# A change to a kernel

A Trainium2 kernel in raw Bass. Each change is traced through the code before it is run; then its result is given, and at the end why.

## The inputs

From the reference program:

~~~python
D_MODEL = 1024
BATCH = 1
SEQ = 256
DEPTH = 2
CTX_LEN = 256
GRID_W = 64
N_MIXERS = 2
N_LAYERS_A = (DEPTH + 1) // 2
N_LAYERS_B = DEPTH // 2
BRANCH_WIDTH = D_MODEL
DA_HEAD_DIM = 64
DA_HEADS = BRANCH_WIDTH // (2 * DA_HEAD_DIM)
DA_QK_WIDTH = DA_HEADS * 2 * DA_HEAD_DIM
DA_IN_WIDTH = 2 * DA_QK_WIDTH + 2 * BRANCH_WIDTH
GQ_HEAD_DIM = 128
GQ_HEADS = BRANCH_WIDTH // GQ_HEAD_DIM
GQ_KV_HEADS = 2
GQ_Q_WIDTH = GQ_HEADS * GQ_HEAD_DIM
GQ_KV_WIDTH = GQ_KV_HEADS * GQ_HEAD_DIM
GQ_IN_WIDTH = GQ_Q_WIDTH + 2 * GQ_KV_WIDTH + BRANCH_WIDTH
ROPE_THETA = 10000.0
Q_BLOCK = 128
NORM_EPS = 1e-6
DEPTH_2 = 1
CHUNK = 64
HEAD_DIM = 64
MIX_WIDTH = D_MODEL
A_WIDTH = MIX_WIDTH // 2
B_WIDTH = MIX_WIDTH - A_WIDTH
A_HEADS = A_WIDTH // HEAD_DIM
B_HEADS = B_WIDTH // HEAD_DIM
KV_LATENT = 128
IDX_HEADS = 4
IDX_DIM = 32
TOPK_MAX = 256
NUM_BUCKETS = 32
MAX_DISTANCE = 128
ROPE_BASE = 10000.0
RMS_EPS = 1e-6
GN_EPS = 1e-5
IN_WIDTH = sum(IN_SIZES)
_drawn_inputs = setup_inputs
def setup_inputs(seed=0):
    out = dict(first_inputs(seed))
    for name, value in second_inputs(seed + 1).items():
        if name != "x":
            out[name + "_2"] = value
    return out
def setup_inputs(seed=0):
    import zlib
    import numpy as np
    out = dict(_drawn_inputs(seed))
    spreads = {}
    factors = {'b_qk_g': 3.729,
     'q_norm_w_2': 8.0,
     'k_norm_w_2': 8.0,
     'kv_norm_w_2': 8.0,
     'rel_bias_2': 14.674,
     'ret_gn_w_2': 103.063,
     'ret_gn_b_2': 93.225,
     'norm2_w_2': 13.773}
    for name, (base, spread) in spreads.items():
        noise = np.random.default_rng([zlib.crc32(name.encode()), seed]).standard_normal(out[name].shape)
        drawn = base * np.exp(spread * noise) if base else spread * noise
        out[name] = __import__('jax').numpy.asarray(drawn.astype(out[name].dtype))
    for name, factor in factors.items():
        out[name] = (out[name] * factor).astype(out[name].dtype)
    return out
~~~

## The kernel

This version passes the check below. Parts that the changes do not touch are left out, as marked.

~~~python
import math
from contextlib import ExitStack
import concourse.bass as bass
from concourse import mybir
F32 = mybir.dt.float32
F32R = mybir.dt.float32r
ALU = mybir.AluOpType
ACTF = mybir.ActivationFunctionType
AX_X = mybir.AxisListType.X
P = 128
D = 1024
KT = D // P
XT = 2
NT = 4
COLS = 512
HALF_KT = 4
# ... lines 17 to 30 left out
FIRST, SECOND = range(HALF_KT), range(HALF_KT, KT)
class Sequence:
    def __init__(self, moved):
        self.moved, self.count, self.last = moved, {}, None
    def note(self, ins, sem):
        self.count[sem.name] = self.count.get(sem.name, 0) + 1
        self.last = (sem, self.count[sem.name])
    def freed(self, ins, name):
        self.last = self.moved(name)
ADA0_ORDER = [0, 2, 1, 3]
BESIDE_IN0 = {(0, 3): ("ada0g", 0), (1, 1): ("ada0g", 1)}
BESIDE_IN0.update({(2 + c, 1 if c < 3 else 0): ("ada1", c) for c in range(4)})
# ... lines 43 to 48 stand in the diff
    plan = []
    for c in range(8):
        plan += both("in0", c)
        for t in range(NT):
            if (c, t) in BESIDE_IN0:
                plan += both(*BESIDE_IN0[(c, t)])
    for stage, chunks in (("out0", 2), ("in1", 5), ("out1", 2), ("in2", 6), ("out2", 2)):
# ... lines 56 to 66 left out
def gemm_tiles(stage, chunk):
    if stage.startswith("ada"):
        return [0]
    if stage == "out0":
        return [0, 1, 2, 3] if chunk else TILES0
    if stage == "in0" or (stage, chunk) == ("in1", 2):
        return [0, 1, 2, 3]
    return [0, 1]
# ... lines 75 to 80 left out
def banks_plan():
    order = {b: [] for b in range(8)}
    place = {}
    def put(name, bank):
        place[name] = (bank, len(order[bank]))
# ... lines 86 to 90 left out
    def units(stage, chunks):
        for c in chunks:
            for t in gemm_tiles(stage, c):
                gemm_unit(stage, c, t)
    def norm(stage, ks=range(KT)):
        for k in ks:
            put((stage, k), 2 + k % 4)
# ... lines 98 to 105 left out
    norm("norm0", range(HALF_KT))
# ... lines 107 to 109 left out
    norm("norm0", range(HALF_KT, KT))
# ... lines 111 to 138 left out
    units("out0", range(2))
    norm("norm1")
    units("in1", range(3))
    for k in range(KT):
        put(("norm1c", k), 4 + k % 2)
    for c in range(3):
        for t in gemm_tiles("in1", c):
# ... lines 146 to 153 left out
    units("in1", range(3, 5))
    to_feature("turn_o1", range(XT))
    units("out1", range(2))
    put(("bias",), 6)
    norm("norm2")
# ... lines 159 to 199 left out
def block_kernel(nc, a, out):
# ... lines 201 to 203 left out
    half_no = {key: g for g, key in enumerate(halves)}
    place = banks_plan()
    ctx = ExitStack()
    with ctx:
# ... lines 208 to 211 left out
        xs = sb("xs", [P, NT, D])
# ... lines 213 to 225 left out
        sc = sb("sc", [P, 8, COLS])
# ... lines 227 to 234 left out
        mod = sb("mod", [P, 2, 2, KT, 2])
# ... lines 236 to 245 left out
        ss = sb("ss", [P, 256])
# ... lines 247 to 254 left out
        xn = zbuf
# ... lines 256 to 286 left out
        psum = ctx.enter_context(nc.psum_tensor("psum", [P, 8, COLS], F32))
# ... lines 288 to 294 left out
        s_v, s_a, s_g = sem("vector_seq"), sem("scalar_seq"), sem("pool_seq")
# ... lines 296 to 300 left out
        s_xn, s_h, s_act = sem("xn_ready"), sem("act_hi_ready"), sem("act_ready")
# ... lines 302 to 304 left out
        s_powin, s_powout = sem("mean_ready"), sem("rstd_ready")
# ... lines 306 to 327 left out
        ss_norm = {("norm0", t): t for t in range(NT)}
        ss_norm.update({("norm1", t): 4 + t for t in range(NT)})
        ss_norm.update({("norm2", t): 8 + t for t in range(XT)})
        ss_norm.update({("norm3", t): 10 + t for t in range(XT)})
# ... lines 332 to 372 left out
        for g, (stage, c, h) in enumerate(halves):
# ... lines 374 to 376 left out
            elif h == 0:
                firsts += 1
                released[g] = (s_wused, firsts)
            else:
                key = (stage, c, 1) if stage == "gu" else (stage, c, gemm_tiles(stage, c)[-1])
# ... lines 382 to 384 left out
        for n, (stage, c, h) in enumerate(loads):
# ... lines 386 to 388 left out
        for n, (stage, c, h) in enumerate(loads):
            if not stage.startswith("ada"):
                emptied[n] = released[half_no[(stage, c, h)]]
            elif h == 0:
# ... lines 393 to 398 left out
        for stage, count in (("norm0", 8), ("turn_o0", 8), ("norm1", 8), ("norm1c", 8), ("turn_o1", 4), ("norm2", 8),
# ... lines 400 to 402 left out
        xn_base = {"norm0": 0, "norm2": 4, "norm3": 6}
        norm_tiles = {"norm0": range(NT), "norm1": range(XT), "norm1c": range(XT, NT), "norm2": range(XT), "norm3": range(XT)}
        def residual_pows(l, tiles):
            order = []
            for i in range(len(tiles) + 2):
                if i >= 2:
                    order.append(((f"norm{l + 1}", tiles[i - 2]), 1))
                if i < len(tiles):
                    order.append(((f"post{l}", tiles[i]), 1))
            return order
# ... lines 413 to 421 stand in the diff
                           + [(("gn", t), 8) for t in range(XT)] + [(("norm3", t), 1) for t in range(XT)]):
            pow_at[key] = (len(pows), n, width)
            pows.append((n, width))
            n += width
# ... lines 426 to 430 left out
        def _(sp):
# ... lines 432 to 443 left out
            for t in range(XT):
                load(xs[:, t, :], a["x"][0, t * P:(t + 1) * P, :], s_xin)
# ... lines 446 to 454 left out
            for c in ADA0_ORDER:
# ... lines 456 to 460 left out
                elif c == ADA0_ORDER[2]:
# ... lines 462 to 488 left out
            for t in range(XT):
                sp.wait_ge(s_outr, 2 * (t + 1))
                sp.dma_start(out[0, t * P:(t + 1) * P, :], xs[:, t, :]).then_inc(s_store, 16)
# ... lines 492 to 494 left out
        def bank_free(name):
            return free[place[name][0]]
# ... lines 497 to 504 left out
        def features1(stage, k):
            return sc[:, 4 + k % 4, 0:XT * P] if stage == "norm1" else v_flat[:, 2048 + XT * P * (k % 4):2048 + XT * P * (k % 4 + 1)]
        def query_rstd(p):
            t, h = divmod(p, HEADS)
            n0 = pow_at[("qk1", h // 4, t)][1] + h % 4
# ... lines 510 to 514 left out
        def last_unit(stage):
            c = GEMM_CHUNKS[stage] - 1
            return (stage, c, gemm_tiles(stage, c)[-1])
        NORM_COLS = {"norm2": C_N1, "norm3": C_N2}
        h_base, n = {}, 0
        for stage, count in (("norm0", 8), ("turn_o0", 8), ("norm1", 8), ("norm1c", 8), ("turn_o1", 4), ("norm2", 8),
                             ("turn_o2", 4), ("norm3", 8), ("hidden", 2 * FFN_STEPS)):
            h_base[stage] = n
            n += count
        act_base = {"norm0": 0, "norm1": 8, "norm1c": 16}
        act_of = {"in0": "norm0", "out0": "turn_o0", "in1": "norm1", "out1": "turn_o1", "in2": "norm2",
                  "out2": "turn_o2", "gu": "norm3"}
        tok_base = {"turn_o0": 0, "turn_o1": NT, "turn_o2": NT + XT}
        before_act = {"norm0": None, "turn_o0": "in0", "norm1": "out0", "turn_o1": "in1", "norm2": "out1",
                      "turn_o2": "in2", "norm3": "out2"}
        rot_units = ([("turn0", c, t) for c in range(4) for t in range(NT)]
                     + [("turn1", c, t) for c in range(3) for t in gemm_tiles("in1", c)]
                     + [("turn_qb", t) for t in range(XT)]
                     + [("turn_kb", t) for t in range(XT)])
        rot_no = {name: n for n, name in enumerate(rot_units)}
# ... lines 535 to 542 stand in the diff
        sq_no = {name: n for n, name in enumerate(sq_order)}
        @block.tensor
        def _(pe):
            def begin(name):
                b, n = place[name]
# ... lines 548 to 550 left out
            def act_ready(stage, c, t, k):
                src = act_of[stage]
                if (stage, c, t, k) == ("in1", 2, XT, 0):
                    pe.wait_ge(s_act, act_base["norm1c"] + KT)
# ... lines 555 to 559 left out
                elif src in NORM_COLS:
                    if t == 0:
                        pe.wait_ge(*moved((src, k)))
                elif k % HALF_KT == 0:
                    pe.wait_ge(*moved((src, t, k // HALF_KT)))
            def gemm_unit(stage, c, t, ks=range(KT)):
                name = (stage, c, t)
                o = psum[:, place[name][0], :] if ks[0] else begin(name)
                g0 = half_no[(stage, c, 0)]
                n = half_width(halves[g0])
                for k in ks:
# ... lines 571 to 578 left out
                    mm = pe.matmul(o[:, 0:n], x_lo, hi[:, kk, :], start=False, stop=(k == KT - 1))
                    if k == HALF_KT - 1 and t == (gemm_tiles(stage, c)[-1] if stage != "gu" else XT - 1):
                        mm.then_inc(s_wused, 1)
                    elif k == KT - 1:
                        mm.then_inc(bank_full(name), 1)
            def ada_half(stage, c, h):
# ... lines 585 to 599 left out
                elif stage != "ada0":
                    mm.then_inc(s_adaused, 1)
            def mod_columns(l, c):
                rows = mod_rows(l, c)
                pe.wait_ge(*moved((f"ada{l}", c, 0)))
                name = (f"mod{l}", c)
# ... lines 606 to 617 left out
            def norm(stage, ks=range(KT)):
                tiles = norm_tiles[stage]
                if stage in ("norm1", "norm1c"):
                    pe.wait_ge(s_xn1, tiles[-1] + 1)
                else:
                    pe.wait_ge(s_xn, xn_base[stage] + len(tiles))
                for k in ks:
                    o = begin((stage, k))
                    for t in tiles:
                        mm = pe.transpose(o[:, tile_cols(t - tiles[0])], xn[:, t, k * P:(k + 1) * P], ident[:])
                    mm.then_inc(bank_full((stage, k)), 1)
# ... lines 629 to 661 left out
            norm("norm0", range(HALF_KT))
            gemm_unit("in0", 0, 0, ks=FIRST)
            ada0(1)
            gemm_unit("in0", 0, 1, ks=FIRST)
            gemm_unit("in0", 0, 2, ks=FIRST)
            ada0(3)
            mod_columns(0, 1)
            norm("norm0", range(4, 6))
            mod_columns(0, 3)
            gemm_unit("in0", 0, 3, ks=FIRST)
            norm("norm0", range(6, KT))
# ... lines 673 to 680 left out
            units = [(c, t) for c in range(6) for t in range(NT)]
            for n, (c, t) in enumerate(units):
                gemm_unit("in0", c, t, ks=range(KT) if c else SECOND)
                if 2 <= n < 2 + 4 * NT:
                    turn(("turn0", *units[n - 2]))
# ... lines 686 to 731 left out
            gemm_unit("out0", 1, 2, FIRST)
            gemm_unit("out0", 1, 3, FIRST)
            gemm_unit("out0", 1, 2, SECOND)
            norm("norm1", FIRST)
            gemm_unit("out0", 1, 3, SECOND)
            norm("norm1", SECOND)
            units = [(c, t) for c in range(3) for t in gemm_tiles("in1", c)]
            for n in range(len(units) + 2):
                if n < len(units):
                    gemm_unit("in1", *units[n])
                if n >= 2:
                    turn(("turn1", *units[n - 2]), 4 if units[n - 2][0] < 2 else 2)
# ... lines 744 to 751 stand in the diff
                pe.wait_ge(*moved(("turn1", c, t)))
            def scores1(p):
                t, h = divmod(p, HEADS)
                o = begin(("s1", p))
# ... lines 756 to 768 left out
            gemm_unit("in1", *z_units1[0], ks=FIRST)
            for p in range(XT * HEADS):
                pe.wait_ge(*moved(("s1", p)))
                turn_probs(("t1", p), sc[:, p % 2, :], NT)
                if p and p % 2 == 0:
                    gemm_unit("in1", *z_units1[p // 4], ks=(FIRST, SECOND)[(p // 2) % 2])
# ... lines 775 to 785 left out
            norm("norm2")
# ... lines 787 to 823 left out
            gemm_unit("in2", 4, 0, FIRST)
            turn(("turn_kb", 0))
            gemm_unit("in2", 4, 0, SECOND)
# ... lines 827 to 957 left out
        def _(act):
            seq = Sequence(moved)
            done_halves = [0]
            def split_through(g):
                while done_halves[0] <= min(g, len(halves) - 1):
                    n = done_halves[0]
                    at, size = load_no[halves[n]], half_size(halves[n])
                    act.wait_ge(landed[at % RAW], landed_at[at])
                    if n >= RING:
                        act.wait_ge(*released[n - RING])
                    seq.note(act.activation(w_hi[:, n % RING, 0:size], raw[:, at % RAW, 0:size],
                                             ACTF.Copy).then_inc(s_whi, 1), s_whi)
                    done_halves[0] += 1
# ... lines 971 to 979 left out
            def square_sum(name, src, dst_junk, accum=None):
                act.wait_ge(*seq.last)
                if accum is None:
                    ins = act.activation(dst_junk, src, ACTF.Square)
                else:
                    ins = act.activation(dst_junk, src, ACTF.Square, accum_out=accum)
                assert seq.count.get(s_sq.name, 0) == sq_no[name], name
                seq.note(ins.then_inc(s_sq, 1), s_sq)
            def norm_modulated(stage, l, k0=0, k1=KT):
                for k in range(k0, k1 + 2):
                    if k in (0, HALF_KT) and k < k1:
                        act.wait_ge(s_mod, 2 * l + 1 + k // HALF_KT)
                    if k < k1:
# ... lines 993 to 996 left out
                        seq.note(act.activation(sc[:, 4 + k % 4, r], psum[:, place[(stage, k)][0], r], ACTF.Identity,
                                                scale=mod[:, l, 0, k, 0:1], bias=mod[:, l, 1, k, 0:1]).then_inc(s_modx, 1), s_modx)
                    if k == 2 and before_act[stage]:
                        act.wait_ge(*finished(last_unit(before_act[stage])))
                    if k >= k0 + 2:
                        act.wait_ge(*moved((stage, k - 2)))
                        seq.note(act.activation(act_hi[:, k - 2, :], sc[:, 4 + (k - 2) % 4, :], ACTF.Copy).then_inc(s_h, 1), s_h)
            def norm(stage):
                act.wait_ge(*finished(last_unit(before_act[stage])))
                c0, r = NORM_COLS[stage], slice(0, XT * P)
                for k in range(KT):
                    act.wait_ge(*finished((stage, k)))
                    seq.note(act.activation(act_hi[:, k, r], psum[:, place[(stage, k)][0], r], ACTF.Identity,
                                            scale=cols[:, c0 + k:c0 + k + 1], bias=zero[:]).then_inc(s_h, 1), s_h)
            def to_feature(stage, tiles, parts=(0, 1)):
                for t in tiles:
                    act.wait_ge(*finished(features_used(stage, t)))
                    for h in parts:
# ... lines 1015 to 1021 left out
                        seq.note(ins.then_inc(s_h, 1), s_h)
            def move(dst, name, n=COLS, scale=1.0, wait_for=None):
# ... lines 1024 to 1029 left out
                seq.freed(act.activation(dst, src, ACTF.Copy, scale=scale).then_inc(bank_free(name), 1), name)
# ... lines 1031 to 1033 left out
            for t in range(XT):
                act.dma_start(xs[:, XT + t, :], a["ctx"][0, t * P:(t + 1) * P, :]).then_inc(s_xin, 16)
# ... lines 1036 to 1038 left out
            for t in range(NT):
                square_sum(("norm0", t), xs[:, t, :], sc[:, 2 * (t % 2):2 * (t % 2) + 2, :].rearrange("p a n -> p (a n)"),
                           ss[:, t:t + 1])
# ... lines 1042 to 1044 left out
            split_through(0)
            move(mod_rows(0, 2), ("ada0", 2, 0))
            norm_modulated("norm0", 0, 0, HALF_KT)
            split_through(1)
            move(mod_rows(0, 1), ("ada0", 1, 0))
            move(mod_rows(0, 3), ("ada0", 3, 0))
            norm_modulated("norm0", 0, HALF_KT, KT)
            split_through(2)
# ... lines 1053 to 1070 left out
            def exp0(p):
# ... lines 1072 to 1076 left out
                for s in range(2):
                    b = place[("s0", p, s)][0]
                    seq.freed(act.activation(sc[:, 2 * (p % 2) + s, 0:n], psum[:, b, 0:n], ACTF.Exp,
                                                 bias=nmax[:, p % 2, s:s + 1], accum_out=rsum[:, p % 2, s:s + 1]).then_inc(bank_free(("s0", p, s)), 1), ("s0", p, s))
            def out0(p):
# ... lines 1082 to 1086 left out
                seq.note(act.activation(vecs[:], psum[:, place[("pv0", p)][0], 0:P], ACTF.Square, scale=r,
                                        accum_out=ss[:, n0:n0 + 1]).then_inc(s_hsq, 1), s_hsq)
                move(qT[:, h, tile_cols(t)], ("pv0", p), n=P, scale=r)
            def beside0(p):
                c, t, ks = BESIDE_ATTENTION0[p]
                if ks[-1] == KT - 1:
# ... lines 1093 to 1100 left out
            for p in range(NT * HEADS):
# ... lines 1102 to 1108 left out
                if p in SPLITS_BESIDE0:
                    split_through(done_halves[0])
# ... lines 1111 to 1115 left out
            def out_unit(stage, c, t):
# ... lines 1117 to 1123 left out
                ins = act.activation(zbuf[:, NT - 1, 0:COLS] if c else sc[:, 7, :], ps, ACTF.Square, accum_out=ss[:, n0 + c:n0 + c + 1])
                if c == 0:
                    seq.freed(ins.then_inc(bank_free(name), 1), name)
                else:
                    seq.note(ins.then_inc(s_psq, 1), s_psq)
            def unit_out0(c, t):
                out_unit("out0", c, t)
                if (c, t) == (0, 2):
# ... lines 1132 to 1140 stand in the diff
                n0 = pow_at[("norm1", t)][1]
                act.activation(xn[:, t, :], xs[:, t, :], ACTF.Copy, scale=rstd[:, n0:n0 + 1]).then_inc(s_xn1, 1)
            def modulated1(stage, k):
                s, last = (0, ("out0", 1, 1)) if stage == "norm1" else (1, ("out0", 1, 3))
                act.wait_ge(s_mod, 3 + k // HALF_KT)
                act.wait_ge(*finished(last))
                act.wait_ge(*finished((stage, k)))
                ps = psum[:, place[(stage, k)][0], 0:XT * P]
# ... lines 1149 to 1154 stand in the diff
                          .then_inc(bank_free((stage, k)), 1), (stage, k))
            out_unit("out0", 1, 0)
            norm_square("norm1", 0, 0)
            out_unit("out0", 1, 1)
            normed1(0)
            norm_square("norm1", 1, 1)
            normed1(1)
            split_through(half_no[("in1", 0, 0)] + 1)
            out_unit("out0", 1, 2)
            for k in FIRST:
                modulated1("norm1", k)
# ... lines 1166 to 1176 stand in the diff
                _, c, t = name
                if c < 2:
                    move(qT[:, 4 * c:4 * c + 4, tile_cols(t)], name, scale=float(P) ** -0.5)
                else:
                    move(kT[:, 0:2, tile_cols(t)], name, n=256)
            def unit1(c, t):
                n = unit_no[(c, t)]
                if n >= 2:
                    move_turned1(("turn1", *units1[n - 2]))
# ... lines 1186 to 1188 left out
                if n >= 2:
                    act.wait_ge(s_powin, pow_at[("qk1", *units1[n - 2])][0] + 1)
                if c == 2:
                    seq.note(act.activation(vbuf[:, t, 0:256], ps[:, 256:512], ACTF.Copy).then_inc(s_a, 1), s_a)
                w = 4 if c < 2 else 2
                square_sum(("qk1", c, t), ps[:, 0:w * P], sc[:, 5 + n % 2, 0:w * P])
# ... lines 1195 to 1203 stand in the diff
                move_turned1(("turn1", *u))
            def exp1(p):
                act.wait_ge(s_mx, NT * HEADS + p + 1)
                if p >= 2:
                    act.wait_ge(*finished(("t1", p - 2)))
                b = place[("s1", p)][0]
                seq.freed(act.activation(sc[:, p % 2, :], psum[:, b, :], ACTF.Exp, scale=query_rstd(p), bias=nmax[:, p % 2, 0:1],
                                             accum_out=rsum[:, p % 2, 0:1]).then_inc(bank_free(("s1", p)), 1), ("s1", p))
            exp1(0)
            z_units1 = [(c, t) for c in (3, 4) for t in range(XT)]
            for p in range(XT * HEADS):
# ... lines 1215 to 1222 left out
                if p == 6:
                    split_through(z_first1 + 3)
                if p == 8:
                    split_through(z_first1 + 4)
            split_through(half_no[("out1", 0, 0)] + 1)
# ... lines 1228 to 1230 left out
            norm_square("norm2", 0, NT)
            split_through(half_no[("in2", 0, 0)] + 1)
            norm_square("norm2", 1, NT + 1)
            norm("norm2")
            split_through(half_no[("in2", 0, 0)] + 2)
            def split():
                split_through(done_halves[0])
            def small_parts(t):
# ... lines 1239 to 1245 left out
                square_sum(("lat", t), ps[:, 0:P], vecs[:], ss[:, ss_lat + t:ss_lat + t + 1])
            def queries(t):
                name = ("in2", 1, t)
                act.wait_ge(*finished(name))
                square_sum(("qa", t), psum[:, place[name][0], :], sc[:, 5 + t, :])
                move(qa_tok[:, t, :], name)
            def latent_parts(t):
# ... lines 1253 to 1258 left out
                seq.freed(act.activation(ikT[:, tile_cols(t)], tp[:, 2 * P:3 * P], ACTF.Copy).then_inc(bank_free(nm), 1), nm)
            def index_relus(t):
                for i in range(4):
                    nm = ("idx", t, i)
                    act.wait_ge(*finished(nm))
                    seq.freed(act.activation(relus[:, t, i, :], psum[:, place[nm][0], 0:256], ACTF.Relu,
                                             scale=32.0 ** -0.5).then_inc(bank_free(nm), 1), nm)
            def key_squares(t):
                nm = ("latent", t)
                act.wait_ge(*finished(nm))
                square_sum(("ka", t), psum[:, place[nm][0], 0:64], vecs[:, 0:64], ss[:, ss_ka + t:ss_ka + t + 1])
# ... lines 1270 to 1305 left out
            for p in range(4):
# ... lines 1307 to 1311 left out
                elif p == 3:
# ... lines 1313 to 1346 left out
            def hidden_hi(j):
                for t in range(XT):
                    act.wait_ge(*finished(("turn_h", j, t)))
                    if j >= 2:
                        act.wait_ge(*released[half_no[("down", j - 2, 0)]])
                    ps = psum[:, 6 + t, 0:256].rearrange("p (k n) -> p k n", k=2)
                    k = 2 * (j % 2)
                    seq.note(act.activation(act_hi[:, k:k + 2, tile_cols(XT + t)], ps, ACTF.Copy).then_inc(s_h, 1), s_h)
# ... lines 1355 to 1392 left out
        def _(dve):
            seq = Sequence(moved)
            done_halves = [0]
            def split_through(g):
                while done_halves[0] <= min(g, len(halves) - 1):
                    n = done_halves[0]
                    r = slice(0, half_size(halves[n]))
                    dve.wait_ge(s_whi, n + 1)
                    at = load_no[halves[n]] % RAW
                    seq.note(dve.tensor_tensor(w_lo[:, at, r], raw[:, at, r],
                                                w_hi[:, n % RING, r].bitcast(F32), ALU.subtract).then_inc(s_wlo, 1), s_wlo)
                    done_halves[0] += 1
# ... lines 1405 to 1413 left out
            def free_bank(name):
                dve.wait_ge(*seq.last)
                seq.freed(dve.tensor_copy(ss[0:1, 255:256], psum[0:1, place[name][0], 0:1]).then_inc(bank_free(name), 1), name)
            def mean_power(key, sums, width, scale, eps=EPS):
                i, n, w = pow_at[key]
                assert i == seq.count.get(s_powin.name, 0) and w == width, key
                seq.note(dve.tensor_scalar(ms[:, n:n + w], sums, scale, eps, ALU.mult, ALU.add).then_inc(s_powin, 1), s_powin)
# ... lines 1421 to 1426 left out
            def norm_in(stage):
# ... lines 1428 to 1432 left out
                for t in tiles:
                    assert seq.count.get(s_xn.name, 0) == xn_base[stage] + t
                    seq.note(dve.tensor_scalar(xn[:, t, :], xs[:, t, :], rs((stage, t)), None, ALU.mult).then_inc(s_xn, 1), s_xn)
            def norm_lo_modulated(stage, l, k0=0, k1=KT):
                for k in range(k0, k1 + 2):
                    if k < k1:
                        dve.wait_ge(s_modx, act_base[stage] + k + 1)
                        r = slice(XT * P, NT * P)
                        seq.freed(dve.tensor_scalar(sc[:, 4 + k % 4, r], psum[:, place[(stage, k)][0], r], mod[:, l, 0, k, 1:2],
                                                    mod[:, l, 1, k, 1:2], ALU.mult, ALU.add).then_inc(bank_free((stage, k)), 1), (stage, k))
                    if k >= k0 + 2:
                        dve.wait_ge(s_h, h_base[stage] + k - 1)
                        seq.note(dve.tensor_tensor(act_lo[:, k - 2, :], sc[:, 4 + (k - 2) % 4, :], act_hi[:, k - 2, :].bitcast(F32),
                                                    ALU.subtract).then_inc(s_act, 1), s_act)
            def norm_lo(stage):
                c0, r = NORM_COLS[stage], slice(0, XT * P)
                for k in range(KT):
                    dve.wait_ge(s_h, h_base[stage] + k + 1)
                    seq.freed(dve.scalar_tensor_tensor(out=act_lo[:, k, r], in0=psum[:, place[(stage, k)][0], r],
                                                       scalar=cols[:, c0 + k:c0 + k + 1], in1=act_hi[:, k, r].bitcast(F32),
                                                       op0=ALU.mult, op1=ALU.subtract).then_inc(bank_free((stage, k)), 1), (stage, k))
            def to_feature(stage, tiles, parts=(0, 1)):
                for t in tiles:
                    dve.wait_ge(*finished(features_used(stage, t)))
                    for h in parts:
                        name = (stage, t, h)
                        dve.wait_ge(s_h, h_base[stage] + 2 * feature_no(stage, t) + h + 1)
# ... lines 1460 to 1462 left out
                        if stage == "turn_o0":
                            ins = dve.scalar_tensor_tensor(out=lo, in0=ps, scalar=cols[:, C_SUB:C_SUB + 1], in1=hi,
                                                           op0=ALU.mult, op1=ALU.subtract)
                        else:
                            ins = dve.tensor_tensor(lo, ps, hi, ALU.subtract)
                        seq.freed(ins.then_inc(bank_free(name), 1), name)
            def rope(src, table, heads, half, dst, src_name=None, on_done=None):
# ... lines 1470 to 1482 left out
                ins = dve.tensor_tensor(tb[:, :, 1, :], x[:, :, 0, :], sins[1], ALU.mult)
                if src_name:
                    seq.freed(ins.then_inc(bank_free(src_name), 1), src_name)
# ... lines 1486 to 1489 left out
                seq.note(dve.tensor_tensor(o[:, :, 1, :], ta[:, :, 1, :], tb[:, :, 1, :], ALU.add).then_inc(s_rot, 1), s_rot)
# ... lines 1491 to 1496 left out
            seq.note(dve.scalar_tensor_tensor(out=silu_t[:, 1, :], in0=silu_t[:, 1, :], scalar=1.0,
                                               in1=silu_t[:, 0, :], op0=ALU.add, op1=ALU.mult).then_inc(s_v, 1), s_v)
# ... lines 1499 to 1502 left out
            seq.freed(dve.tensor_copy(cols[:, 0:N_COLS], psum[:, place[("cols",)][0], 0:N_COLS]).then_inc(bank_free(("cols",)), 1), ("cols",))
# ... lines 1504 to 1515 left out
            seq.note(dve.tensor_reduce(lam_s[:, 0:2], prod, AX_X, ALU.add).then_inc(s_lamin, 1), s_lamin)
            def mod_sums(l, c):
# ... lines 1518 to 1524 left out
                seq.freed(dve.tensor_tensor(mod[:, l, 1 - w, r], ps, b, ALU.add).then_inc(bank_free(nm), 1), nm)
                if w:
# ... lines 1527 to 1529 left out
                    seq.note(dve.scalar_tensor_tensor(out=mod[:, l, 0, r], in0=mod[:, l, 0, r], scalar=1.0, in1=g,
                                                       op0=ALU.add, op1=ALU.mult).then_inc(s_mod, 1), s_mod)
# ... lines 1532 to 1568 left out
            def comb0(p):
# ... lines 1570 to 1581 left out
                seq.note(dve.scalar_tensor_tensor(out=sc[:, 4 + p % 2, 0:n], in0=sc[:, 2 * (p % 2) + 1, 0:n],
                                                   scalar=r[:, 2:3], in1=sc[:, 2 * (p % 2), 0:n],
                                                   op0=ALU.mult, op1=ALU.add).then_inc(s_comb, 1), s_comb)
            def gate_z(dst, name):
                dve.wait_ge(s_tanh, n_tanh[0] + 1)
                n_tanh[0] += 1
                seq.freed(dve.scalar_tensor_tensor(out=dst, in0=dst, scalar=1.0, in1=psum[:, place[name][0], :],
                                                       op0=ALU.add, op1=ALU.mult).then_inc(bank_free(name), 1), name)
            n_tanh = [0]
            def sub_mean(t):
                dve.wait_ge(s_hsq, STEPS0.index((t, HEADS - 1)) + 1)
                n0 = 32 + 8 * t
                mean_power(("sub", t), ss[:, n0:n0 + 8], 8, 1.0 / P)
# ... lines 1595 to 1603 left out
            def beside0(p):
                c, t, ks = BESIDE_ATTENTION0[p]
                if ks[-1] == KT - 1:
# ... lines 1607 to 1610 left out
            for p in range(NT * HEADS):
# ... lines 1612 to 1616 left out
                if p - 1 in SPLITS_BESIDE0:
                    split_through(done_halves[0])
# ... lines 1619 to 1632 left out
            def gates1(c):
                nm = ("gate1", 0, c)
                r = slice(c * COLS, (c + 1) * COLS)
                dve.wait_ge(*finished(nm))
                seq.freed(dve.tensor_tensor(gate1[:, r], psum[:, place[nm][0], :], k_flat[:, D + c * COLS:D + (c + 1) * COLS],
                                            ALU.add).then_inc(bank_free(nm), 1), nm)
                dve.wait_ge(*seq.last)
                seq.note(dve.tensor_tensor(gate1[:, r], gate1[:, r], k_flat[:, 2 * D + c * COLS:2 * D + (c + 1) * COLS], ALU.mult)
                         .then_inc(s_v, 1), s_v)
            def gates0(c):
# ... lines 1643 to 1645 left out
                for s in range(2):
                    nm = ("gate0", s, c)
                    seq.freed(dve.tensor_tensor(sc[:, 2 * c + s, :], psum[:, place[nm][0], :], k_flat[:, r],
                                                ALU.add).then_inc(bank_free(nm), 1), nm)
# ... lines 1650 to 1652 left out
            def post_mean(l, t):
                stage = f"out{l}"
                gate = gate1 if l else gate0[:, t // XT, :]
                dve.wait_ge(*moved((stage, 0, t)))
                seq.note(dve.tensor_tensor(y_tok[:, t, 0:COLS], y_tok[:, t, 0:COLS], gate[:, 0:COLS], ALU.mult).then_inc(s_v, 1), s_v)
                name = (stage, 1, t)
                dve.wait_ge(s_psq, l * NT + gemm_tiles(stage, 1).index(t) + 1)
                n0 = ss_post[(stage, t)]
                seq.note(dve.tensor_tensor(ss[:, n0:n0 + 1], ss[:, n0:n0 + 1], ss[:, n0 + 1:n0 + 2], ALU.add).then_inc(s_v, 1), s_v)
                dve.wait_ge(*seq.last)
                mean_power((f"post{l}", t), ss[:, n0:n0 + 1], 1, 1.0 / D)
                seq.freed(dve.tensor_tensor(y_tok[:, t, COLS:D], psum[:, place[name][0], :], gate[:, COLS:D],
                                            ALU.mult).then_inc(bank_free(name), 1), name)
            def residual(l, t):
                dve.wait_ge(*seq.last)
                seq.note(dve.scalar_tensor_tensor(out=xs[:, t, :], in0=y_tok[:, t, :], scalar=rs((f"post{l}", t)),
                                                   in1=xs[:, t, :], op0=ALU.mult, op1=ALU.add).then_inc(s_res, 1), s_res)
            def norm_mean(stage, t):
                squares((stage, t))
                n0 = ss_norm[(stage, t)]
                mean_power((stage, t), ss[:, n0:n0 + 1], 1, 1.0 / D)
            def normed(stage, t):
                seq.note(dve.tensor_scalar(xn[:, t, :], xs[:, t, :], rs((stage, t)), None, ALU.mult).then_inc(s_xn, 1), s_xn)
            def residual_steps(l, tiles, i):
                stage = f"norm{l + 1}"
                if 1 <= i <= len(tiles):
                    residual(l, tiles[i - 1])
                if i >= 2:
                    norm_mean(stage, tiles[i - 2])
                if i < len(tiles):
                    post_mean(l, tiles[i])
                if i >= 2:
                    normed(stage, tiles[i - 2])
# ... lines 1686 to 1691 stand in the diff
            gates0(0)
            run_chunk("out0", 0, lambda c, t: None)
            gates0(1)
            for t in range(XT):
                post_mean(0, t)
# ... lines 1697 to 1711 stand in the diff
                    g = qk_g[:, 0, 64 * (s ^ w):64 * (s ^ w) + 64]
                    seq.note(dve.tensor_tensor(rope_q[:, w, :, s, :], rope_b[:, w], g.unsqueeze(1).broadcast_to((P, XT, 64)),
                                               ALU.mult).then_inc(s_v, 1), s_v)
            units1 = [(c, t) for c in range(3) for t in gemm_tiles("in1", c)]
            unit_no = {u: n for n, u in enumerate(units1)}
            def unit1(c, t):
                n, w = unit_no[(c, t)], 4 if c < 2 else 2
                name = ("in1", c, t)
                key = ("qk1", c, t)
                squares(key)
                n0 = 80 + 4 * n
                dve.wait_ge(*seq.last)
                seq.note(dve.tensor_reduce(ss[:, n0:n0 + w], sc[:, 5 + n % 2, 0:w * P].rearrange("p (h d) -> p h d", d=P),
# ... lines 1725 to 1739 stand in the diff
                    ins = dve.scalar_tensor_tensor(out=buf[:, tile_cols(h)], in0=psum[:, place[name][0], tile_cols(h)],
                                                   scalar=r[:, h:h + 1], in1=qk_g[:, 1, :],
                                                   op0=ALU.mult, op1=ALU.mult)
                    if h == w - 1:
                        seq.freed(ins.then_inc(bank_free(name), 1), name)
                    else:
                        seq.note(ins.then_inc(s_v, 1), s_v)
                if t < XT:
                    rope(buf, (rope_b[:, 0, t, :], rope_b[:, 1, t, :]), w, 64, rot_buf(nm))
                else:
# ... lines 1750 to 1755 stand in the diff
                dve.wait_ge(*finished(("s1", p)))
                b = place[("s1", p)][0]
                if p >= 2:
                    dve.wait_ge(*moved(("s1", p - 2)))
# ... lines 1760 to 1763 left out
            def out1(p):
                t, h = divmod(p, HEADS)
                dve.wait_ge(*finished(("pv1", p)))
                seq.freed(dve.tensor_scalar(qT[:, h, tile_cols(t)], psum[:, 7, 0:P], rinv[:, p % 2, 0:1], None,
                                                ALU.mult).then_inc(bank_free(("pv1", p)), 1), ("pv1", p))
# ... lines 1769 to 1771 left out
            for p in range(XT * HEADS):
# ... lines 1773 to 1782 left out
                if p == 7:
                    split_through(z_first1 + 3)
                if p == 9:
                    split_through(z_first1 + 4)
# ... lines 1787 to 1792 left out
            split_through(half_no[("out1", 0, 0)] + 1)
# ... lines 1794 to 1798 left out
            split_through(half_no[("in2", 0, 0)] + 1)
# ... lines 1800 to 1803 left out
            split_through(half_no[("in2", 0, 0)] + 2)
            def split():
                split_through(done_halves[0])
            def latent(t):
                name = ("in2", 0, t)
                squares(("lat", t))
                mean_power(("lat", t), ss[:, ss_lat + t:ss_lat + t + 1], 1, 1.0 / P)
                seq.freed(dve.tensor_scalar(lat[:, t, :], psum[:, place[name][0], 0:P], rs(("lat", t)), None,
                                            ALU.mult).then_inc(bank_free(name), 1), name)
            def query_means(t):
                squares(("qa", t))
                n0 = 120 + 8 * t
                seq.note(dve.tensor_reduce(ss[:, n0:n0 + 8], sc[:, 5 + t, :].rearrange("p (h d) -> p h d", d=64),
                                            AX_X, ALU.add).then_inc(s_v, 1), s_v)
                dve.wait_ge(*seq.last)
                mean_power(("qa", t), ss[:, n0:n0 + 8], 8, 1.0 / 64)
# ... lines 1820 to 1824 left out
            def keys2(t):
# ... lines 1826 to 1828 left out
                mean_power(("ka", t), ss[:, ss_ka + t:ss_ka + t + 1], 1, 1.0 / 64)
# ... lines 1830 to 1837 left out
            def index_scores(t):
                acc = score[:, t, :]
                for i in range(4):
                    dve.wait_ge(*moved(("idx", t, i)))
                    r = relus[:, t, i, :]
                    if i:
                        dve.wait_ge(*seq.last)
                        seq.note(dve.scalar_tensor_tensor(out=acc, in0=r, scalar=iw[:, t, i:i + 1], in1=acc,
                                                           op0=ALU.mult, op1=ALU.add).then_inc(s_v, 1), s_v)
# ... lines 1847 to 1864 left out
            def decayed(h):
# ... lines 1866 to 1872 left out
                seq.freed(dve.tensor_tensor(m[:, 256:384], ps[:, 256:384], decay[:, h, 0:P], ALU.mult).then_inc(bank_free(nm), 1), nm)
            def centred(t):
# ... lines 1875 to 1879 left out
                seq.note(dve.tensor_reduce(ss[:, n0:n0 + 8], y, AX_X, ALU.add).then_inc(s_v, 1), s_v)
                dve.wait_ge(*seq.last)
                seq.note(dve.tensor_scalar(ss[:, n0:n0 + 8], ss[:, n0:n0 + 8], 1.0 / 64, None, ALU.mult).then_inc(s_v, 1), s_v)
                dve.wait_ge(*seq.last)
                seq.note(dve.tensor_tensor(yc, y, ss[:, n0:n0 + 8].unsqueeze(2).broadcast_to((P, 8, 64)), ALU.subtract).then_inc(s_yc, 1), s_yc)
                free_bank(nm)
            def logits(p):
# ... lines 1887 to 1891 left out
                for e in range(2):
                    nm = ("s2", p, e)
                    dve.wait_ge(*finished(nm))
                    seq.freed(dve.scalar_tensor_tensor(out=buf[:, 256 * e:256 * e + 256], in0=psum[:, place[nm][0], 0:256],
                                                       scalar=r[:, 2 * hp + e:2 * hp + e + 1], in1=biasm[:, t, 2 * hp + e, ::-1],
                                                       op0=ALU.mult, op1=ALU.add).then_inc(bank_free(nm), 1), nm)
# ... lines 1898 to 1900 left out
            def out2(p):
# ... lines 1902 to 1908 left out
                seq.freed(dve.tensor_tensor(dst, ps, rinv[:, p % 2, 0:2].unsqueeze(2).broadcast_to((P, 2, 64)), ALU.mult)
                          .then_inc(bank_free(("pv2", p)), 1), ("pv2", p))
            def group_mean(t):
                squares(("gn", t))
                n0 = 140 + 16 * t + 8
                seq.note(dve.tensor_reduce(ss[:, n0:n0 + 8], sc[:, 6 + t, :].rearrange("p (h d) -> p h d", d=64), AX_X, ALU.add).then_inc(s_v, 1), s_v)
                dve.wait_ge(*seq.last)
                mean_power(("gn", t), ss[:, n0:n0 + 8], 8, 1.0 / 64, GN_EPS)
            def group_norm(t, first, last):
                yc = sc[:, 4 + t, :].rearrange("p (h d) -> p h d", d=64)
                flat = sc[:, 4 + t, :]
                for i in range(first, last):
# ... lines 1921 to 1925 left out
                    elif i == 2:
                        seq.note(dve.tensor_tensor(flat, flat, gn_wb[:, 1, :], ALU.add).then_inc(s_v, 1), s_v)
# ... lines 1928 to 2001 left out
            def add_out(c, t):
# ... lines 2003 to 2005 left out
                seq.freed(dve.tensor_tensor(v, v, psum[:, place[nm][0], :], ALU.add).then_inc(bank_free(nm), 1), nm)
# ... lines 2007 to 2019 left out
            def gate_up(j, t):
# ... lines 2021 to 2024 left out
                seq.note(dve.scalar_tensor_tensor(out=sc[:, 2 + t, 0:256], in0=th, scalar=1.0, in1=psum[:, 4 + t, 0:256],
                                                   op0=ALU.add, op1=ALU.mult).then_inc(s_v, 1), s_v)
# ... lines 2027 to 2029 left out
                seq.freed(dve.scalar_tensor_tensor(out=hid, in0=sc[:, 2 + t, 0:256], scalar=0.5,
                                                       in1=psum[:, 4 + t, 256:512], op0=ALU.mult, op1=ALU.mult).then_inc(bank_free(nm), 1), nm)
            def hidden_lo(j):
                for t in range(XT):
                    dve.wait_ge(s_h, h_base["hidden"] + 2 * j + t + 1)
# ... lines 2035 to 2037 left out
                    seq.freed(dve.tensor_tensor(act_lo[:, k:k + 2, tile_cols(XT + t)], ps, hi, ALU.subtract).then_inc(bank_free(("turn_h", j, t)), 1), ("turn_h", j, t))
# ... lines 2039 to 2047 left out
            for t in range(XT):
                for c in range(2):
# ... lines 2050 to 2052 left out
                    seq.note(dve.tensor_tensor(v, v, psum[:, place[nm][0], :], ALU.add).then_inc(s_outr, 1), s_outr)
# ... lines 2054 to 2088 left out
def kernel(**inputs):
# ... lines 2090 to 2098 left out
    for key, v in arrays.items():
        args[key[3:]] = nc.dram_tensor(key, v.shape, mybir.dt.from_np(v.dtype), kind="ExternalInput").ap()
# ... lines 2101 to 2104 left out
~~~

## The check

Each version is built for the chip and then run in the instruction-level simulator with its race detector on. The run must end, and the outputs must be finite and agree with the reference within bounds. A version can fail by a data race, a semaphore race, a deadlock, NaN or inf, wrong values, a read of memory that it has not written, or a refusal by the build. The simulator fills memory that was never written with NaN and refuses most reads of bytes that still belong to an earlier tile.

## Change 1, to the kernel above

~~~diff
--- before.py
+++ after.py
@@ -43,6 +43,7 @@
 COLUMNS_IN0 = {(2 + c, 3 if c < 3 else 2): c for c in range(4)}
 BESIDE_IN1 = {(0, 0): 4, (1, 1): 5}
 GATE_IN1 = {(1, 0): 0, (2, 1): 1}
+NORM_IN1 = {(1, 1): range(0, 4), (2, 0): range(4, 8)}
 def loads_plan():
     def both(stage, c):
         return [(stage, c, h) for h in range(2)]
@@ -413,9 +414,9 @@
         pows, pow_at, n = [], {}, 0
         for key, width in ([(("norm0", t), 1) for t in range(NT)]
                            + [(("sub", t), 8) for t in TILES0]
-                           + [((name, t), 1) for pair in ((0, 1), (1, 2)) for t in range(2 * pair[0], 2 * pair[1])
-                              for name in ("post0", "norm1")]
-                           + [(("qk1", c, t), 4 if c < 2 else 2) for c in range(3) for t in gemm_tiles("in1", c)]
+                           + [((name, t), 1) for t in range(3) for name in ("post0", "norm1")]
+                           + [(("qk1", 0, 0), 4), (("post0", 3), 1), (("qk1", 0, 1), 4), (("norm1", 3), 1)]
+                           + [(("qk1", c, t), 4 if c < 2 else 2) for c in (1, 2) for t in gemm_tiles("in1", c)]
                            + residual_pows(1, range(XT))
                            + [(("lat", t), 1) for t in range(XT)] + [(("qa", t), 8) for t in range(XT)]
                            + [(("ka", t), 1) for t in range(XT)]
@@ -535,8 +536,9 @@
         def rot_buf(name):
             return sc[:, rot_no[name] % 3, :]
         z_first0, z_first1 = half_no[("in0", 6, 0)], half_no[("in1", 3, 0)]
-        sq_order = ([("norm0", t) for t in range(NT)] + [("norm1", t) for t in range(NT)]
-                    + [("qk1", c, t) for c in range(3) for t in gemm_tiles("in1", c)]
+        sq_order = ([("norm0", t) for t in range(NT)] + [("norm1", t) for t in range(3)]
+                    + [("qk1", 0, 0), ("qk1", 0, 1), ("norm1", 3)]
+                    + [("qk1", c, t) for c in (1, 2) for t in gemm_tiles("in1", c)]
                     + [("norm2", t) for t in range(XT)] + [("lat", t) for t in range(XT)]
                     + [("qa", t) for t in range(XT)] + [("ka", t) for t in range(XT)]
                     + [("gn", t) for t in range(XT)] + [("norm3", t) for t in range(XT)])
@@ -744,8 +746,8 @@
                 if n < len(units) and units[n] in BESIDE_IN1:
                     for h in range(2):
                         ada_half("ada1", BESIDE_IN1[units[n]], h)
-                if n < len(units) and units[n][0] == 1:
-                    norm("norm1c", (FIRST, SECOND)[units[n][1]])
+                if n < len(units) and units[n] in NORM_IN1:
+                    norm("norm1c", NORM_IN1[units[n]])
                 if n < len(units) and units[n] in GATE_IN1:
                     gate_row(1, 0, GATE_IN1[units[n]])
             for c, t in units:
@@ -1132,9 +1134,7 @@
                     to_feature("turn_o0", [1, 3])
             def norm_square(stage, t, at):
                 act.wait_ge(s_res, at + 1)
-                square_sum((stage, t), xs[:, t, :],
-                           sc[:, 2 * (t % 2):2 * (t % 2) + 2, :].rearrange("p a n -> p (a n)"),
-                           ss[:, ss_norm[(stage, t)]:ss_norm[(stage, t)] + 1])
+                square_sum((stage, t), xs[:, t, :], xn[:, t, :], ss[:, ss_norm[(stage, t)]:ss_norm[(stage, t)] + 1])
             run_chunk("out0", 0, unit_out0)
             def normed1(t):
                 act.wait_ge(s_powout, pow_at[("norm1", t)][0] + 1)
@@ -1149,6 +1149,8 @@
                 scale, bias = mod[:, 1, 0, k, s:s + 1], mod[:, 1, 1, k, s:s + 1]
                 seq.note(act.activation(act_hi[:, k, XT * P * s:XT * P * (s + 1)], ps, ACTF.Identity, scale=scale,
                                         bias=bias).then_inc(s_h, 1), s_h)
+                if stage == "norm1" and k % 2:
+                    return
                 if k >= 4:
                     act.wait_ge(s_act, act_base[stage] + k - 3)
                 seq.freed(act.activation(features1(stage, k), ps, ACTF.Identity, scale=scale, bias=bias)
@@ -1166,11 +1168,8 @@
             out_unit("out0", 1, 3)
             for k in SECOND:
                 modulated1("norm1", k)
+            split_through(half_no[("in1", 0, 0)] + 2)
             norm_square("norm1", 2, 2)
-            norm_square("norm1", 3, 3)
-            normed1(2)
-            normed1(3)
-            split_through(half_no[("in1", 0, 0)] + 2)
             units1 = [(c, t) for c in range(3) for t in gemm_tiles("in1", c)]
             unit_no = {u: n for n, u in enumerate(units1)}
             def move_turned1(name):
@@ -1195,9 +1194,13 @@
                 if n and units1[n - 1] in BESIDE_IN1:
                     part = BESIDE_IN1[units1[n - 1]]
                     move(mod_rows(1, part), ("ada1", part, 0))
-                if c == 1:
-                    for k in (FIRST, SECOND)[t]:
-                        modulated1("norm1c", k)
+                if (c, t) == (0, 0):
+                    normed1(2)
+                elif (c, t) == (0, 1):
+                    norm_square("norm1", 3, 3)
+                    normed1(3)
+                for k in NORM_IN1.get((c, t), ()):
+                    modulated1("norm1c", k)
             for c in range(3):
                 run_chunk("in1", c, unit1, ahead=4 if c else 3)
             for u in units1[-2:]:
@@ -1686,6 +1689,10 @@
             def lo1(stage, k):
                 s = 0 if stage == "norm1" else 1
                 r = slice(XT * P * s, XT * P * (s + 1))
+                if stage == "norm1" and k % 2:
+                    dve.wait_ge(s_h, h_base[stage] + k + 1)
+                    seq.freed(dve.tensor_scalar(features1(stage, k), psum[:, place[(stage, k)][0], 0:XT * P], mod[:, 1, 0, k, s:s + 1],
+                                                mod[:, 1, 1, k, s:s + 1], ALU.mult, ALU.add).then_inc(bank_free((stage, k)), 1), (stage, k))
                 dve.wait_ge(*moved((stage, k)))
                 seq.note(dve.tensor_tensor(act_lo[:, k, r], features1(stage, k), act_hi[:, k, r].bitcast(F32),
                                             ALU.subtract).then_inc(s_act, 1), s_act)
@@ -1697,15 +1704,12 @@
                 residual(0, t)
                 norm_mean("norm1", t)
             split_through(half_no[("in1", 0, 0)] + 1)
+            for k in range(KT):
+                lo1("norm1", k)
             post_mean(0, 2)
             residual(0, 2)
-            for k in range(KT):
-                lo1("norm1", k)
+            split_through(half_no[("in1", 0, 0)] + 2)
             norm_mean("norm1", 2)
-            post_mean(0, 3)
-            residual(0, 3)
-            norm_mean("norm1", 3)
-            split_through(half_no[("in1", 0, 0)] + 2)
             rope_q = sc[:, 7, :].rearrange("p (w t s d) -> p w t s d", w=2, t=XT, s=2)
             for w in range(2):
                 for s in range(2):
@@ -1725,15 +1729,19 @@
                                             AX_X, ALU.add).then_inc(s_v, 1), s_v)
                 dve.wait_ge(*seq.last)
                 mean_power(key, ss[:, n0:n0 + w], w, 1.0 / P)
-                if c == 1:
-                    for k in (FIRST, SECOND)[t]:
-                        lo1("norm1c", k)
                 nm = ("turn1", c, t)
                 rot_free(nm)
                 if c < 2:
                     rope(psum[:, place[name][0], :], (rope_q[:, 0, t], rope_q[:, 1, t]), w, 64, rot_buf(nm), name)
-                    if n and units1[n - 1] in GATE_IN1:
-                        gates1(GATE_IN1[units1[n - 1]])
+                    if (c, t) == (0, 0):
+                        post_mean(0, 3)
+                        residual(0, 3)
+                    elif (c, t) == (0, 1):
+                        norm_mean("norm1", 3)
+                    elif t:
+                        gates1(0)
+                    for k in NORM_IN1.get((c, t), ()):
+                        lo1("norm1c", k)
                     return
                 r, buf = rs(key), sc[:, 5 + n % 2, w * P:2 * w * P] if t < XT else rot_buf(nm)
                 for h in range(w):
@@ -1750,6 +1758,8 @@
                     seq.note(dve.memset(ss[0:1, 255:256], 0.0).then_inc(s_rot, 1), s_rot)
                 if n and units1[n - 1] in GATE_IN1:
                     gates1(GATE_IN1[units1[n - 1]])
+                for k in NORM_IN1.get((c, t), ()):
+                    lo1("norm1c", k)
             for c in range(3):
                 run_chunk("in1", c, unit1, ahead=4 if c else 3)
             def max1(p):
~~~

### Trace

1. Hunks in order:
 - `NORM_IN1` sets where the norm1c blocks run: (1,1) and (2,0).
 - `pows` order: post0/norm1 for t=0..2, then qk1(0,0), post0 3, qk1(0,1), norm1 3, then the rest.
 - `sq_order` changes likewise.
 - PE: norm1c issue point (banks 4, 5).
 - ACT `norm_square`: junk goes to `xn[:, t, :]` instead of sc 0..3.
 - ACT `modulated1`: for norm1 with odd k it returns after the hi write.
 - ACT: `split_through(+2)` comes earlier; the tile 2 and 3 work moves into units.
 - DVE `lo1`: computes and frees odd k itself.
 - DVE: the lo1 loop now precedes `post_mean(0, 2)`; tile 3 moves into units (0,0) and (0,1).
 - DVE `unit1`: gates1 and lo1 placement.

2. Does the DVE order match `pows`, given `assert i == seq.count.get(s_powin.name, 0)`? DVE issues post0 0, norm1 0, post0 1, norm1 1, then post0 2, norm1 2. Unit (0,0) issues qk1(0,0), then post0 3. Unit (0,1) issues qk1(0,1), then norm1 3. Units (1,*) and (2,*) follow. The entries agree one for one. Widths are kept and columns come from `pow_at`, as in `query_rstd`.

3. ACT squares: norm1 0, 1, 2; unit (0,0) gives qk1(0,0); unit (0,1) gives qk1(0,1) and then norm1 3. This equals `sq_order`, with 4+4+8 entries before norm2 in both versions.

4. Odd k in norm1. At k=1 ACT writes act_hi, incrementing s_h to 18 (h_base is 16), and returns. DVE waits `h_base[stage] + k + 1` = 18, then reads bank 3. ACT's only read of that bank is therefore complete, so the two engines do not collide there. DVE increments bank_free once, so the count per bank is unchanged. The following `dve.wait_ge(*moved((stage, k)))` is met by DVE's own completion, and it orders the subtract after the write; that wait is needed, since DRAIN does not make a same-engine read-after-write safe.
 mod was awaited by ACT through s_mod before that s_h, so it is visible. The operands are PSUM in, SBUF out, with [P,1] scalars: legal on VectorE.

5. Is features1 reused too early? k=4 on ACT waits s_act ≥ 9, so the lo1 k=0 read is complete; k=6 waits 11, so k=2 is. k=5 is written by DVE over slot 5, which DVE read at k=1. The wait `dve.wait_ge(*moved((stage, k)))` at k=3 is met by DVE's own multiply-add of k=3, which comes after the k=1 subtract and so covers it, so this write-after-read is ordered. DVE's multiply then add rounds apart from ACT's fused form by an ulp, which lo absorbs.

6. Can the early lo1 loop starve `post_mean(0, 2)`? PE norm1 needs banks 2..5, freed by ACT (even) and DVE (odd). Bank 5 at k=7 needs k=3 freed, and DVE frees it inside the same loop. Besides the norm1 banks and `s_act`, ACT needs out0 (1,2) and (1,3) finished, which PE issues around the norms. A stall would need out0 (1,2) to occupy one of banks 2..5 ahead of norm1; the lines in `gemm_unit` of the plan are left out, so this is not settled. (1,3) cannot be there, as its release already followed lo1.

7. Tile 3 chain. PE in1(0,1) may wait for the bank of out0 (1,3). DVE frees it in unit (0,0), which needs only in1(0,0), its squares and the rope: no cycle. ACT unit (0,0) runs `normed1(2)`, fed by DVE's norm_mean 2 before the units. ACT unit (0,1) squares qk1(0,1) first, then waits s_res 4, incremented by `residual(0, 3)` in DVE unit (0,0). DVE `norm_mean("norm1", 3)` follows the rope, and then `normed1(3)` proceeds. PE asks for s_xn1 ≥ 4 only at n=3, after gemm (1,1). Its inputs are the earlier norm1 features, so it closes.

8. New junk in xn, which is zbuf. `out_unit` also writes `zbuf[:, NT - 1, 0:COLS]`, but on ACT and earlier; `square_sum` waits `seq.last`. Then `normed1` overwrites the tile after s_powout, which follows the square through DVE. Tiles 2 and 3 are disjoint from the tiles 0, 1 that PE transposes for norm1. Old gate contents of tile 0: s_res 1 needs out0 (1,0), issued after all of chunk 0, so every tile's features were already consumed. norm2 has the same chain through out1. The removed sc junk also keeps sc 0..2 clear for `rot_buf` during units.

9. norm1c banks 4 and 5. Would gate row 0 at n=2, now ahead of the norm, meet an order fixed in `place`? The plan puts all eight norm1c consecutively. In the earlier version k 0..3 came before gate 0, turn(0,1) and ada part 5, and k 4..7 after them; any of these in banks 4 or 5 would have blocked. So none of them uses those banks. The same holds for gemm units (1,1) onward.

10. norm1c consumers. ACT (1,1) handles k 0..3 and (2,0) k 4..7; DVE lo1 runs at the same units. For (2,0) the c==2 path does not return, so the last loop is reached. At k=4 ACT needs s_act 17, given by DVE in (1,1). PE in1(2,2) waits s_act 24, issued at n=6 after the norm at n=4. Its v write follows `finished`, hence follows every lo1 read of v_flat.

11. `elif t: gates1(0)`: (0,0) and (0,1) are taken first and (1,0) has t=0, so it fires only at (1,1), as before. The split moved up on ACT is mirrored on DVE before norm_mean 2.

12. y_tok tile 3 and gate0 now live through unit (0,0), while rope scratch and `mod_rows` writes occur nearby. Their allocations are left out, so no overlap is shown. qT writes start at unit (1,0), after `normed1(3)`, hence after the residual.

13. No fault is established. The riskiest new access is DVE reading norm1's odd banks, closed by `dve.wait_ge(s_h, h_base[stage] + k + 1)`. Residual doubt lies in hidden aliases and bank choices. The forecast is a pass.

Verdict before the run: it passes the check (chance of passing: 80 in 100).

### Result

The version passed the check. It also gave the right result on a Trainium2 chip.

## Why change 1 passed

A near version failed with a data race:

~~~text
RaceCondition: Single-core race (core 0)
WRITE(sc) without proper synchronization with prior op WRITE(sc) which is Activation instruction #292, but this WRITE is only synchronized with Activation instructions through #290.
Prior Instruction I-5553 : ACT Activation wait:S[bank6_free]>=42 out=[dt.float32@sc_set+1024:[[4096, 128], [1, 1024]], dt.float32@ss_set+7:[[256, 128], [1, 1]]] in=[dt.float32@xs_set+3072:[[4096, 128], [1, 1024]], 0, 1, 0] func=ActivationFunctionType.Square  update:S[square_sum_ready]++1
[cut]
~~~

From that version to this one:

~~~diff
--- before.py
+++ after.py
@@ -1135,7 +1135,5 @@
             def norm_square(stage, t, at):
                 act.wait_ge(s_res, at + 1)
-                square_sum((stage, t), xs[:, t, :],
-                           sc[:, 2 * (t % 2):2 * (t % 2) + 2, :].rearrange("p a n -> p (a n)"),
-                           ss[:, ss_norm[(stage, t)]:ss_norm[(stage, t)] + 1])
+                square_sum((stage, t), xs[:, t, :], xn[:, t, :], ss[:, ss_norm[(stage, t)]:ss_norm[(stage, t)] + 1])
             run_chunk("out0", 0, unit_out0)
             def normed1(t):
~~~

The easiest place to break is the tile 3 square, which now runs in ACT unit (0,1), where DVE is already writing rope results. `rot_buf` gives slot `rot_no % 3`. Sixteen turn0 units come first, so turn1 (0,0), (0,1), (1,0) take sc[1], sc[2], sc[0].

The near version's `norm_square` put its junk for t=3 in `sc[:, 2:4]`. The message's prior operation matches it: Square, sc offset 1024 elements (2 × COLS), 1024 elements long, accumulator at ss column 7, which is `ss_norm[("norm1", 3)]`. The later WRITE is cut from the message; likely it is a DVE rope write for unit (0,1). In that unit DVE has waited only for the qk1 (0,1) square, which ACT issues before the norm1 square, consistent with the gap between #290 and #292.

In the kernel before the change, `norm_square("norm1", 3, 3)` preceded all ACT units, so the first qk1 square that DVE awaited came later on the same engine.

Here the junk goes to `xn[:, t, :]`. For tile 3, `normed1(3)` rewrites those bytes only after `s_powout`, and PE reads them only after `s_xn1` reaches 4. The deciding rule is the message's: two engines writing the same bytes need a wait that covers the earlier write.

The trace in hindsight. Step 8 decided it: xn junk "keeps sc 0..2 clear for `rot_buf` during units", the point the near version's race confirms, though the slot arithmetic was not worked out. Recounted: s_h 18, s_act 9, 11, 17 and 24, s_xn1 4, s_res 4, and the pow and square orders all agree. Step 1 overstates one move: the tile 2 square, `norm_square("norm1", 2, 2)`, stays ahead of the ACT units, as step 3 has it, and only `normed1(2)` and the tile 3 work move into them. Step 13 named the odd-bank read as riskiest; the demonstrated hazard was the sc junk. Step 9's inference leaves out turn1 (1,0), which now falls between the norm1c halves and formerly followed both. Steps 6, 9 and 12 rested on left-out lines; the pass settles for this build that the bank order does not block and that no unsynchronised alias was found, and the chip run gave the right result.

To carry over. When a step is moved later into a loop where another engine works, check its discarded output too: list who else writes that scratch in the new place, and whether the wait there covers this write or only an earlier one.
